# A change to a kernel

A Trainium2 kernel in raw Bass. Each change is traced through the code before it is run; then its result is given, and at the end why.

## The inputs

From the reference program:

~~~python
D_MODEL = 2048
BATCH = 1
SEQ = 256
DEPTH = 1
DEC_BATCH = 1
DEC_SEQ = 256
PAST_LEN = 128
RET_HEADS = 8
RET_DK = 128
RET_DV = 128
RET_QK = RET_HEADS * RET_DK
RET_WIDTH = RET_HEADS * RET_DV
CHUNK = 128
DIFF_HEADS = 8
DIFF_DQK = 64
DIFF_DV = 128
DIFF_QK = DIFF_HEADS * 2 * DIFF_DQK
DIFF_WIDTH = DIFF_HEADS * DIFF_DV
Q_BLOCK = 128
MIX_WIDTH = RET_WIDTH + DIFF_WIDTH
P_IN = 2 * RET_QK + 2 * RET_WIDTH + 2 * DIFF_QK + DIFF_WIDTH
PEER_HEADS = 8
PEER_NKEYS = 128
PEER_N = PEER_NKEYS * PEER_NKEYS
PEER_QDIM = 256
PEER_TOPK = 16
TOKEN_BLOCK = 128
EPS = 1e-6
kernel_name = "hybrid_retention_diffattn_peer_encoder"
_drawn_inputs = setup_inputs
def setup_inputs(seed: int = 0) -> dict:
    key = jax.random.key(seed)
    ks = jax.random.split(key, 32)
    f32 = jnp.float32
    nrm = lambda k, shape, s: jax.random.normal(k, shape, f32) * s
    base_logit = jnp.log(2.0 ** (5.0 + jnp.arange(RET_HEADS, dtype=f32)) - 1.0)
    return {
        "x_prompt": nrm(ks[0], (BATCH, SEQ, D_MODEL), 1.0),
        "x_sample": nrm(ks[1], (DEC_BATCH, DEC_SEQ, D_MODEL), 1.0),
        "c_prompt": nrm(ks[2], (BATCH, D_MODEL), 1.0),
        "c_sample": nrm(ks[3], (DEC_BATCH, D_MODEL), 1.0),
        "ada_w": nrm(ks[4], (DEPTH, D_MODEL, 6 * D_MODEL), 0.5 * D_MODEL ** -0.5),
        "ada_b": nrm(ks[5], (DEPTH, 6 * D_MODEL), 0.02),
        "mix_pre_w": 1.0 + nrm(ks[6], (DEPTH, D_MODEL), 0.02),
        "mix_post_w": 1.0 + nrm(ks[7], (DEPTH, D_MODEL), 0.02),
        "ffn_pre_w": 1.0 + nrm(ks[8], (DEPTH, D_MODEL), 0.02),
        "ffn_post_w": 1.0 + nrm(ks[9], (DEPTH, D_MODEL), 0.02),
        "w_in": nrm(ks[10], (DEPTH, D_MODEL, P_IN), D_MODEL ** -0.5),
        "w_out": nrm(ks[11], (DEPTH, MIX_WIDTH, D_MODEL), MIX_WIDTH ** -0.5),
        "ret_decay_fwd": base_logit[None] + nrm(ks[12], (DEPTH, RET_HEADS), 0.1),
        "ret_decay_bwd": base_logit[None] + nrm(ks[13], (DEPTH, RET_HEADS), 0.1),
        "ret_gn_w": 1.0 + nrm(ks[14], (DEPTH, RET_WIDTH), 0.02),
        "diff_lambda_q1": nrm(ks[15], (DEPTH, DIFF_DQK), 0.1),
        "diff_lambda_k1": nrm(ks[16], (DEPTH, DIFF_DQK), 0.1),
        "diff_lambda_q2": nrm(ks[17], (DEPTH, DIFF_DQK), 0.1),
        "diff_lambda_k2": nrm(ks[18], (DEPTH, DIFF_DQK), 0.1),
        "diff_subln_w": 1.0 + nrm(ks[19], (DEPTH, DIFF_DV), 0.02),
        "peer_w_query": nrm(ks[20], (DEPTH, D_MODEL, PEER_HEADS * PEER_QDIM), D_MODEL ** -0.5),
        "peer_sub_keys": nrm(ks[21], (DEPTH, PEER_HEADS, 2, PEER_NKEYS, PEER_QDIM // 2), (PEER_QDIM // 2) ** -0.5),
        "peer_u": nrm(ks[22], (DEPTH, PEER_N, D_MODEL), D_MODEL ** -0.5),
        "peer_v": nrm(ks[23], (DEPTH, PEER_N, D_MODEL), D_MODEL ** -0.5),
    }
def setup_inputs(seed=0):
    import zlib
    import numpy as np
    out = dict(_drawn_inputs(seed))
    spreads = {}
    factors = {'ffn_post_w': 8.0, 'ret_gn_w': 2.908}
    for name, (base, spread) in spreads.items():
        noise = np.random.default_rng([zlib.crc32(name.encode()), seed]).standard_normal(out[name].shape)
        drawn = base * np.exp(spread * noise) if base else spread * noise
        out[name] = __import__('jax').numpy.asarray(drawn.astype(out[name].dtype))
    for name, factor in factors.items():
        out[name] = (out[name] * factor).astype(out[name].dtype)
    return out
~~~

## The kernel

This version passes the check below. Parts that the changes do not touch are left out, as marked.

~~~python
import math
import numpy as np
P = 128
D = 2048
KD = D // P
SEQ = 256
GROUPS = 2
TPG = SEQ // P
NT = GROUPS * TPG
T = NT * P
HEADS = 8
QUARTERS = (0, 16, 48, 88, 128)
DQK = 64
MODS = 6
NB = 512
# ... lines 16 to 30 left out
LAM_INIT = 0.8 - 0.6 * math.exp(-0.3 * 0)
PEER_HEADS = 8
NKEYS = 128
TOPK = 16
SLOTS = PEER_HEADS * TOPK
# ... lines 36 to 43 stand in the diff
S8 = 8
NSB = NKEYS // S8
VW = 256
# ... lines 47 to 53 stand in the diff
EARLY = 15
# ... lines 55 to 64 stand in the diff
    ORDER += [("up", b) for b in range(max(EARLY, S8 * _s + 1), min(S8 * _s + S8 + 1, NKEYS))]
    ORDER += [("down", VG * _s + g) for g in range(VG)]
GATHERS = [[] for _ in range(UNITS + 1)]
for _n in range(DOTS):
    GATHERS[DOT0 + _n * (TURN - 1 - DOT0) // DOTS].append(_n)
    GATHERS[TURN + 3 + _n * (UNITS - TURN - 4) // DOTS].append(DOTS + _n)
def products_by(group):
    return (group + 1) * TABLE_UNITS * 3 * KD // NGROUP
HALF_AT = [next(n for n in range(NGROUP) if products_by(n) >= j * 3 * KD + 2 * KD) for j in range(TABLE_UNITS)]
DONE_AT = [next(n for n in range(NGROUP) if products_by(n) >= (j + 1) * 3 * KD) for j in range(TABLE_UNITS)]
def slots_of(turn):
    return [(0, S8, S8 + 1)[turn]] + list(range(1, S8))
# ... lines 77 to 84 stand in the diff
    from concourse import mybir
    from contextlib import ExitStack
    f32, i32, u32, f32r = mybir.dt.float32, mybir.dt.int32, mybir.dt.uint32, mybir.dt.float32r
    ALU, ACT, AX = mybir.AluOpType, mybir.ActivationFunctionType, mybir.AxisListType.X
    ds = bass.ds
    with ExitStack() as ctx:
        def sbuf(name, shape, dtype=f32):
            return ctx.enter_context(nc.sbuf_tensor("sb_" + name, shape, dtype))
        def semaphore(name):
            return ctx.enter_context(nc.semaphore(name))
# ... lines 95 to 97 left out
        X0, H0, M0, W0 = (sum(sizes[:n]) for n in range(4))
        big_x, big_h, big_m, big_w = (arena[:, a:a + n] for a, n in zip((X0, H0, M0, W0), sizes))
        small = sbuf("small", [P, 11264])
        def placed(name, at, shape, dtype=f32):
            return nc.alloc_sbuf_tensor_at("sb_" + name, shape, dtype, offset=base + 4 * at)
        def rounded(name, at, shape):
            return placed(name, at, shape, f32r)
        ret_out = sbuf("ret_out", [P, 8 * P])
        tops = sbuf("tops", [P, PIECE])
        ident = sbuf("ident", [P, P])
        cols = sbuf("cols", [P, 96])
        tiny = sbuf("tiny", [P, 512])
        SM = sum(sizes)
        x_sb = big_x[:, :].rearrange("p (t d) -> p t d", t=NT)
        h_hi = rounded("h_hi", H0, [P, KD, T])
        h_lo = rounded("h_lo", M0, [P, KD, T])
        w_raw = placed("w_raw", W0, [P, 2, WT])
# ... lines 115 to 119 left out
        def carver(arena):
            at = [0]
            def take(n):
                at[0] += n
                assert at[0] <= arena.shape[1], at[0]
                return arena[:, at[0] - n:at[0]]
            return take
        take = carver(small)
# ... lines 128 to 142 left out
        take = carver(small[:, 5 * D:])
# ... lines 144 to 146 left out
        half_ring = [big_w[:, a:a + 2 * WT].rearrange("p (k n) -> p k n", n=NB) for a in (4 * WT, 0, 2 * WT)]
# ... lines 148 to 151 left out
        mix_lo = rounded("mix_lo", M0, [P, KD, T])
        post1_sb = small[:, 2 * D:3 * D]
        gate1_sb = [small[:, (4 - g) * D:(5 - g) * D] for g in range(GROUPS)]
        x_t = [placed(f"x_t{t}", SM + a, [P, D])[:, :] for t, a in enumerate((2 * D, 0, D, 5 * D))]
# ... lines 156 to 158 left out
        take = carver(big_w[:, 6 * WT + 2 * T:6 * WT + 4 * T])
# ... lines 160 to 163 left out
        h2_t = placed("h2_t", M0, [P, KD, T])
        LOOP = D
        h2x = placed("h2x", X0, [P, D])[:, :]
        raw_ring = placed("raw_ring", X0 + LOOP, [P, RAW, D])
        raw_lo = rounded("raw_lo", X0 + LOOP, [P, RAW, D])
        h2a = o_sb[:, 0, :]
        WQ0, WQ1, WQ2, WQ3 = H0 + D, H0 + 2 * D, W0, H0 + 3 * D
        wq_first = [placed(f"wq_first{m}", W0 + 4096 + m * D, [P, KD, P]) for m in range(2)]
        wq_ring = [placed(f"wq_ring{n}", a, [P, KD, P]) for n, a in enumerate((WQ0, WQ1, WQ2, WQ3))]
        hot = placed("hot", H0 + D, [P, 4, 2, GROUP, NKEYS])
        by_slot = placed("by_slot", H0 + D + 4 * 2 * GROUP * NKEYS, [P, 3, ND])
        gather_ring = placed("gather_ring", H0 + D, [P, GRING, D])
        y_t = placed("y_t", M0, [P, KD, ND])
        acc_a = placed("acc_a", M0 + KD * ND, [P, D])[:, :]
        acc_x = placed("acc_x", W0, [P, D])[:, :]
# ... lines 179 to 186 stand in the diff
        eidx_last = take(SLOTS).bitcast(u32)
# ... lines 188 to 209 stand in the diff
        onehot = take(NT * 256).rearrange("p (t k i) -> p t k i", t=NT, k=TOPK)
        slot_keys = take(2 * NT * SLOTS).rearrange("p (m t s) -> p m t s", m=2, t=NT)
        gates = take(NT * SLOTS).rearrange("p (t s) -> p t s", t=NT)
        gates_e = take(NT * SLOTS).rearrange("p (t s) -> p t s", t=NT)
# ... lines 214 to 217 left out
        sums = take(NT * PEER_HEADS)
        at = W0 + LOOP
        post2_sb = placed("post2_sb", at, [P, D])[:, :]
        gate2_sb = [placed(f"gate2_sb{g}", at + (1 + g) * D, [P, D])[:, :] for g in range(GROUPS)]
        last_x = [placed(f"last_x{t}", a, [P, D])[:, :] for t, a in enumerate((at + 3 * D, at + 4 * D, H0 + D, H0 + 2 * D))]
        def kept(b):
            if b < 5:
                return acc_a[:, b * ND:(b + 1) * ND]
            if b < 6:
                return acc_x[:, 0:ND]
            if b < 10:
                return early_w[:, b, :]
            if b < 14:
                return acc_x[:, (b - 9) * ND:(b - 8) * ND]
            return gelu_sb[:, b % 2, :]
        take = carver(tiny)
# ... lines 234 to 250 left out
        iota = sbuf("iota", [P, NKEYS])
# ... lines 252 to 266 left out
        take = carver(ret_out)
# ... lines 268 to 272 left out
        psum = ctx.enter_context(nc.psum_tensor("ps_all", [P, 8 * NB], f32))
        def bank(i):
            return psum[:, i * NB:(i + 1) * NB]
# ... lines 276 to 286 left out
        S = {n: semaphore("s_" + n) for n in names}
        block = ctx.enter_context(nc.Block())
        def wait(eng, name, value):
            if not isinstance(value, int) or value > 0:
                eng.wait_ge(S[name], value)
        def wait_alone(eng, name, value):
            wait(eng, name, value)
# ... lines 294 to 299 left out
        def _(sp):
            sp.dma_start(silu_c, ct).then_inc(S["consts"], 16)
            sp.dma_start(silu_r, c_rows).then_inc(S["consts"], 16)
            sp.dma_start(ident[:, :], ident_c).then_inc(S["consts"], 16)
            sp.dma_start(iota[:, :], iota_c).then_inc(S["consts"], 16)
            sp.dma_start(cols_in[0:2 * KD, :], ada_b[0, 0:2 * D].rearrange("(c p) -> c p", p=P)).then_inc(S["consts"], 16)
            sp.dma_start(cols_in[2 * KD:N_COLS, :], rows).then_inc(S["consts"], 16)
# ... lines 307 to 448 left out
            def unit_load(k):
                kind, n = ORDER[k]
                rows_ = u_t[n] if kind == "up" else v_t[n // VG, n % VG]
# ... lines 452 to 457 left out
            for a in range(XG):
                sp.dma_start(h2x[a * XT:(a + 1) * XT, :], o_sb[P - XT:P, NT - 1, :]).then_inc(S["h2x_in"], 16)
# ... lines 460 to 462 left out
            sp.wait_ge(S["h2x_in"], 16 * XG)
# ... lines 464 to 476 left out
            def stage_store(n, quarters=(0,)):
                sp.wait_ge(S["g_ev"], PER_STAGE * (n + 1))
                if n < NSTAGE - 1:
                    sp.dma_start(g_d[n], stage[n % 2][:, :, :].rearrange("p i c -> p (i c)")).then_inc(S[f"g_out{n % 2}"], 16)
                    return
                for q in quarters:
# ... lines 483 to 494 stand in the diff
                    unit_load(k + RAW)
            for k in range(PRE - 1):
# ... lines 497 to 505 stand in the diff
                    next_load(PRE + DONE_AT.index(n))
                if n % PER_STAGE == PER_STAGE - 1:
# ... lines 508 to 527 stand in the diff
                        sp.dma_start(gate2_sb[g], mod_d[g:g + 1, 5 * D:6 * D].partition_broadcast(P)).then_inc(S["fin_in"], 16)
                    for t in range(2):
                        sp.dma_start(last_x[t], x1_d[t * P:(t + 1) * P, :]).then_inc(S["last_in"], 16)
            sp.wait_ge(S["gr_used"], 2 * DOTS)
            for t in range(2, NT):
# ... lines 533 to 538 left out
        def _(pe):
            mm = nc.tensor.matmul
            def ada_half(n):
# ... lines 542 to 544 left out
                for k in range(KD // 2):
                    kk = n % 2 * KD // 2 + k
                    last = mm(bank(j % 2)[0:GROUPS, :], silu_c[:, kk * GROUPS:(kk + 1) * GROUPS], half_ring[n % 3][:, k, :],
                              start=kk == 0, stop=kk == KD - 1)
                last.then_inc(S["half_done"], 1)
            def row_transposes(j):
                pe.wait_ge(S["ada_ev"], 2 * j + 1)
                for v in range(4):
                    last = nc.tensor.transpose(bank(3)[:, v * GROUPS:(v + 1) * GROUPS], mod_row[:, v * P:(v + 1) * P],
                                               ident[0:GROUPS, 0:GROUPS])
# ... lines 555 to 564 left out
            nc.tensor.transpose(bank(3)[:, 0:N_COLS], cols_in[0:N_COLS, :], ident[0:N_COLS, 0:N_COLS]).then_inc(S["colsT"], 1)
# ... lines 566 to 596 left out
            def project(h, n):
                wait(pe, "w_low", 8 * h + n + 1)
                r = n % 2
                if n < 4:
                    wait(pe, "gate", 4 * (h - 1) + n + 1)
                    first = isinstance(h, int) and h == 0 and n == 0
# ... lines 603 to 735 left out
            nc.tensor.transpose(bank(0)[0:GROUPS * LATE, 0:P], late_all[:, 0:GROUPS * LATE], ident[:, :]).then_inc(S["late_t"], 1)
            nc.tensor.transpose(bank(1)[:, 0:3 * KD], rows2, ident[0:3 * KD, 0:3 * KD]).then_inc(S["late_t"], 1)
# ... lines 738 to 812 left out
            def up_product(k, b, i, place, r):
                acc = bank(r[1])[:, 0:ND]
# ... lines 815 to 817 left out
                if i < 2 * KD:
                    kk, part = i // 2, h2_lo if i % 2 else h2_hi
                    last = mm(acc, raw_hi[:, r[0], kk * P:(kk + 1) * P], part[:, kk, :], start=i == 0, stop=False)
# ... lines 821 to 825 left out
                kk = i - 2 * KD
                last = mm(acc, raw_lo[:, place, kk * P:(kk + 1) * P], h2_hi[:, kk, :], start=False, stop=kk == KD - 1)
                if kk == KD - 1:
                    last.then_inc(S["un_done"], 1)
            def up_unit(k, b, place, r):
                for i in range(3 * KD):
                    up_product(k, b, i, place, r)
# ... lines 833 to 843 left out
            for v, src in enumerate((slot_keys[:, 0], slot_keys[:, 1], gates)):
                for t in range(NT - 1):
                    last = nc.tensor.transpose(bank(4 + v)[:, t * P:(t + 1) * P], src[:, 1 + t, :], ident[:, :])
            last.then_inc(S["bs_t"], 1)
            for i in range(2 * KD, 3 * KD):
                up_product(PRE - 1, PRE - 1, i, (PRE - 1) % RAW, ((PRE - 1) % 2, (PRE - 1) % 2))
            pe.wait_ge(S["bs_ev"], 1)
# ... lines 851 to 857 stand in the diff
                for i in range(products_by(n - 1), products_by(n)):
                    b = PRE + i // (3 * KD)
                    up_product(b, b, i % (3 * KD), b % RAW, (b % 2, b % 2))
            for b in range(PRE + TABLE_UNITS, EARLY):
                early_unit(b)
            pe.wait_ge(S["g_ev"], NGROUP)
            def down_unit(k, s, g, place, r, slots):
                wait(pe, "un_hi", k + 1)
                wait(pe, "w_lo", S8 * s + S8)
                wait(pe, "y_ev", VG * s + g - 1)
                accs = [bank(2 + 2 * (g % 2) + c)[:, 0:ND] for c in range(2)]
                for c in range(2):
                    for e in range(S8):
                        v = raw_hi[:, r, e * VW + c * P:e * VW + (c + 1) * P]
                        mm(accs[c], v, w_hi[:, slots[e], :], start=e == 0, stop=False)
                        last = mm(accs[c], v, w_lo[:, slots[e], :], start=False, stop=False)
                last.then_inc(S["un_half"], 1)
                wait(pe, "un_lo", k + 1)
                for c in range(2):
                    for e in range(S8):
                        last = mm(accs[c], raw_lo[:, place, e * VW + c * P:e * VW + (c + 1) * P], w_hi[:, slots[e], :],
                                  start=False, stop=e == S8 - 1)
                last.then_inc(S["un_done"], 1)
            def super_block(s, turn, ups):
                at = 1 + 2 * S8 * turn
                for j in range(ups):
                    up_unit(1 + 2 * S8 * s + j, S8 * s + 1 + j, (at + j) % RAW, ((at + j) % 2, (1 + j) % 2))
                for g in range(VG):
                    j = ups + g
                    down_unit(1 + 2 * S8 * s + j, s, g, (at + j) % RAW, (at + j) % 2, slots_of(turn))
            for k in range(EARLY, 1 + 4 * S8):
                kind, n = ORDER[k]
                if kind == "up":
# ... lines 891 to 893 left out
            with pe.Fori(0, (NSB - 4) // 3) as i:
                for turn in range(3):
                    super_block(3 * i + 2 + turn, (2 + turn) % 3, S8)
            super_block(NSB - 2, (NSB - 2) % 3, S8)
            super_block(NSB - 1, (NSB - 1) % 3, S8 - 1)
            pe.wait_ge(S["y_ev"], NKEYS)
            for t, (at, n) in enumerate(STORES):
                y0 = 4 * NB * (t % 2)
# ... lines 902 to 914 stand in the diff
            acti = nc.scalar.activation
            act.wait_ge(S["consts"], 96)
            acti(silu_e, silu_c, ACT.Exp, scale=-1.0).then_inc(S["silu_e"], 1)
            acti(silu_re, silu_r, ACT.Exp, scale=-1.0).then_inc(S["silu_e"], 1)
            act.wait_ge(S["lg_e"], 1)
            acti(lg_t[0], lg_t[0], ACT.Exp, scale=-1.0).then_inc(S["lg_e"], 1)
            act.wait_ge(S["lg_e"], 3)
            acti(lam_dot[:, 0:2], lam_dot[:, 0:2], ACT.Exp).then_inc(S["lg_e"], 1)
            act.wait_ge(S["colsT"], 1)
            acti(bias1, bank(3)[:, 0:2 * KD].rearrange("p (r k) -> p r k", r=2), ACT.Copy)
            acti(cols[:, PRE1:SUB + 1], bank(3)[:, 2 * KD:N_COLS], ACT.Copy).then_inc(S["cols_ev"], 1)
            def row_evacuate(j):
                act.wait_ge(S["half_done"], 2 * j + 2)
                wait(act, "row_t", j)
                acti(mod_row, bank(j % 2)[0:GROUPS, :], ACT.Copy).then_inc(S["ada_ev"], 1)
                act.wait_ge(S["row_t"], j + 1)
                wait(act, "mod_b", j - 1)
                acti(raw1[:, j % 2], bank(3)[:, 0:4 * GROUPS].rearrange("p (r c g) -> p r c g", r=2, c=2), ACT.Copy)\
                    .then_inc(S["ada_ev"], 1)
            def modulate(*ns):
                for n in ns:
# ... lines 936 to 942 left out
                    for g in range(GROUPS):
                        last = acti(h_tmp[:, n % 2, g * SEQ:(g + 1) * SEQ], bank(4 + n % 4)[:, g * SEQ:(g + 1) * SEQ], ACT.Identity,
                                    scale=scale1[:, k, g:g + 1], bias=shift1[:, k, g:g + 1])
                    last.then_inc(S["h_tmp"], 1)
                    act.wait_ge(S["h_tmp"], n + 1)
                    acti(h_hi[:, k, :], h_tmp[:, n % 2, :], ACT.Copy).then_inc(S["h_high"], 1)
            row_evacuate(0)
            for t in range(NT):
                act.wait_ge(S["x_in"], 16 * NT)
                wait(act, "sumsq", t)
                acti(psum[:, 4 * NB:8 * NB], x_sb[:, t, :], ACT.Square, accum_out=ss_x[:, t:t + 1]).then_inc(S["sumsq"], 1)
# ... lines 954 to 960 left out
            def split_high(h, n):
# ... lines 962 to 964 left out
                acti(w_high[:, n % 2, 0:w], w_raw[:, n % 2, 0:w], ACT.Copy).then_inc(S["w_high"], 1)
            def decay_exp(a):
                act.wait_ge(S["dlog"], a + 1)
                wait(act, "ret_pd", 2 * a)
                acti(decay_tab, decay_log, ACT.Exp).then_inc(S["dtab"], 1)
            def evacuate(h, n):
# ... lines 971 to 974 left out
                if n < 4:
                    wait(act, "ret_s" if n < 2 else "dif_s", 2 * h if n < 2 else 4 * h)
                    dst = (k_t, q_t, dk_t, dq_t)[n]
                    acti(dst, bank(n), ACT.Copy, scale=P ** -0.5 if n == 0 else 1.0).then_inc(S["proj_ev"], 1)
                else:
# ... lines 980 to 986 left out
                    acti(e_g[:, t, :], v[:, 1, :], ACT.Exp, scale=-1.0).then_inc(S["proj_ev"], 1)
            def soft_exp(a, u):
                wait(act, "dif_m", 4 * a + u // TPG * TPG + 2)
                for m in range(2):
                    last = acti(soft[:, u, m, :], soft[:, u, m, :], ACT.Exp, bias=nmax[:, u, m:m + 1],
                                accum_out=esum[:, u, m:m + 1])
# ... lines 993 to 1002 left out
            def out_evacuate(a, w):
# ... lines 1004 to 1006 left out
                scale = sub_w if w else cols[:, ds(GN + a, 1)]
                acti(mix_out_sb[:, w, :], bank(4 + w), ACT.Copy, scale=scale).then_inc(S["out_te"], 1)
# ... lines 1009 to 1057 left out
            def wo_high(b, half):
# ... lines 1059 to 1061 left out
                acti(w_high[:, half, :], w_raw[:, half, :], ACT.Copy).then_inc(S["w_high"], 1)
            def mix_high(w):
# ... lines 1064 to 1066 left out
                acti(mix_hi[:, ks, :], mix_t[:, ks, :], ACT.Copy).then_inc(S["mix_hi"], 1)
# ... lines 1068 to 1086 left out
            for w in range(2):
                k = w * HEADS + a
                act.wait_ge(S["out_t"], 2 * a + w + 1)
                acti(mix_t[:, k, :], bank(4 + w), ACT.Copy, scale=sub_w if w else cols[:, GN + a:GN + a + 1]).then_inc(S["out_te"], 1)
                act.wait_ge(S["out_te"], 2 * a + w + 1)
                acti(mix_hi[:, k, :], mix_t[:, k, :], ACT.Copy).then_inc(S["mix_hi"], 1)
            for b in range(D // WOC):
                if b + 1 < D // WOC:
                    wo_high(b + 1, 0)
                for t in range(NT):
                    act.wait_ge(S["wo_mm"], b * NT + t + 1)
                    wait(act, "o_sq", b * NT + t - 3)
                    acti(junk_o[:, t, :], bank(4 * (b % 2) + t)[:, 0:WOC], ACT.Square, accum_out=ss_part[:, t, b:b + 1]).then_inc(S["o_sq"], 1)
                if b + 1 < D // WOC:
                    wo_high(b + 1, 1)
            def x1_square(t):
                act.wait_ge(S["x1"], t + 1)
                acti(x_t[t], o_sb[:, t, :], ACT.Square, accum_out=ss_x[:, 4 + t:5 + t]).then_inc(S["x1_sq"], 1)
            def h2_evacuate(t, kks):
                for kk in kks:
                    act.wait_ge(S["h2tr"], 4 * t + kk + 1)
                    for j in range(4):
                        k = 4 * kk + j
                        last = acti(h2_t[:, k, t * P:(t + 1) * P], bank(4 * (t % 2) + kk)[:, j * P:(j + 1) * P], ACT.Identity,
                                    scale=scale2_cols[:, t // TPG, k:k + 1], bias=shift2_cols[:, t // TPG, k:k + 1])
# ... lines 1112 to 1117 left out
            def query_evacuate(hd, m):
                wait(act, "q_mm", 2 * hd + m + 1)
                wait(act, "sc_mm", 2 * (hd - 1) + m + 1)
                acti(qt_sb[:, m, :], bank(m), ACT.Copy).then_inc(S["q_ev"], 1)
            def unit_high(k):
# ... lines 1123 to 1125 left out
                acti(raw_hi[:, k % 2, :], raw_ring[:, k % RAW, :], ACT.Copy).then_inc(S["un_hi"], 1)
            def up_gelu(k, b):
                wait(act, "un_done", k + 1)
                if b >= EARLY:
                    wait(act, "w_lo", b - 1)
                acti(kept(b) if b < EARLY else gelu_sb[:, b % 2, :], bank(b % 2)[:, 0:ND], ACT.Gelu).then_inc(S["gelu"], 1)
            def w_high_part(b):
# ... lines 1133 to 1143 stand in the diff
                    query_evacuate(hd, m)
                if hd == 0:
                    acti(h2_hi[:, :, :], h2_t[:, :, D0:D0 + ND], ACT.Copy).then_inc(S["h2_hi"], 1)
                if hd == 5:
                    unit_high(0)
                    unit_high(1)
            for k in range(PRE - 1):
                unit_high(k + 2)
                up_gelu(k, k)
                if k == 2:
                    act.wait_ge(S["gl_in"], 1)
                    acti(gates_e, gates_e, ACT.Exp).then_inc(S["gl_exp"], 1)
            unit_high(PRE + 1)
            act.wait_ge(S["bs_t"], 1)
            acti(by_slot[:, :, :], psum[:, 4 * NB:7 * NB].rearrange("p (v n) -> p v n", v=3)[:, :, 0:ND], ACT.Copy).then_inc(S["bs_ev"], 1)
            up_gelu(PRE - 1, PRE - 1)
            act.wait_ge(S["xe_in"], 32 * XG)
            for n in range(NGROUP):
                table_out(n)
                if n in HALF_AT:
                    unit_high(PRE + HALF_AT.index(n) + 2)
                if n in DONE_AT:
                    up_gelu(PRE + DONE_AT.index(n), PRE + DONE_AT.index(n))
            for q in range(4):
                act.wait_ge(S[f"g_quarter{q}"], 16)
            unit_high(EARLY)
            up_gelu(EARLY - 2, EARLY - 2)
            for b in range(4):
                w_high_part(b)
            unit_high(EARLY + 1)
            for b in range(4, S8):
                w_high_part(b)
            up_gelu(EARLY - 1, EARLY - 1)
            w_high_part(S8)
            for k in range(EARLY + 1, UNITS):
                if k + 1 < UNITS:
                    unit_high(k + 1)
                if ORDER[k - 1][0] == "up":
                    up_gelu(k - 1, ORDER[k - 1][1])
                    w_high_part(ORDER[k - 1][1])
                if k == EARLY + VG:
                    act.wait_ge(S["un_done"], EARLY + VG)
                    for b in range(S8 + 1, EARLY):
# ... lines 1187 to 1193 stand in the diff
                    act.wait_ge(S["yt_done"], t)
                    act.wait_ge(S["sq_done"], t)
                y = psum[:, 4 * NB * ((t - 1) % 2):4 * NB * ((t - 1) % 2 + 1)] if t else acc_a
                acti(gather_ring[:, 2, :], y, ACT.Square, accum_out=ss_out[:, t:t + 1]).then_inc(S["sq_done"], 1)
        @block.vector
        def _(dve):
            vec = nc.vector
            chain = [0]
            def link(ins):
                chain[0] += 1
                ins.then_inc(S["dve"], 1)
                dve.wait_ge(S["dve"], chain[0])
# ... lines 1206 to 1246 left out
            for n in range(2):
                last = vec.tensor_tensor_reduce(out=lam_in[:, 2 * n, :], in0=lam_in[:, 2 * n, :], in1=lam_in[:, 2 * n + 1, :],
                                                scale=1.0, scalar=0.0, op0=ALU.mult, op1=ALU.add, accum_out=lam_dot[:, n:n + 1])
# ... lines 1250 to 1259 left out
            for t in range(NT):
                vec.tensor_scalar(diag1[:, t, :], ident[:, :], rstd_x[:, t:t + 1], None, ALU.mult).then_inc(S["diag"], 1)
# ... lines 1262 to 1269 left out
            def dot_piece(n):
# ... lines 1271 to 1274 left out
                vec.tensor_tensor_reduce(out=piece, in0=piece, in1=silu_a[:, 1, :], scale=1.0, scalar=0.0, op0=ALU.mult,
                                         op1=ALU.add, accum_out=dots1[:, j, r, 1:2]).then_inc(S["pc_used"], 1)
# ... lines 1277 to 1303 left out
            def dif_soft(a, u, link):
# ... lines 1305 to 1312 left out
                vec.tensor_reduce(nmax[:, units, m], soft[:, units, m, :], axis=AX, op=ALU.max, negate=True).then_inc(S["dif_m"], 1)
# ... lines 1314 to 1351 left out
            def late_piece(n, w, silu, place, part, used):
                half, c = n % 2, n // 2
                wait(dve, f"col_in{place}", part + (16 * DOT_PIECES // 3 if place < 3 else 0))
                wait(dve, "col_used", used)
                vec.tensor_tensor_reduce(out=products, in0=w, in1=silu[0], scale=1.0, scalar=0.0, op0=ALU.mult, op1=ALU.add,
                                         accum_out=mod_part[:, half, 0, c:c + 1]).then_inc(S["col_a"], 1)
                wait(dve, "col_a", used + 1)
                vec.tensor_tensor_reduce(out=w, in0=w, in1=silu[1], scale=1.0, scalar=0.0, op0=ALU.mult, op1=ALU.add,
                                         accum_out=mod_part[:, half, 1, c:c + 1]).then_inc(S["col_used"], 1)
            def late_pieces(h, pieces):
                for n in pieces:
                    half, place = n % 2, n % 4
# ... lines 1364 to 1462 left out
            def o_root(first):
                tiles = slice(first, first + 2)
                dve.wait_ge(S["o_sq"], LAST * NT + first + 2)
# ... lines 1466 to 1474 left out
            def x1_root(first):
                dve.wait_ge(S["x1_sq"], first + 2)
                root(slice(4 + first, 6 + first), rstd_x[:, 4 + first:6 + first])
                for t in range(first, first + 2):
                    wait(dve, "h2tr", 4 * (t - 1))
                    vec.tensor_scalar(diag[:, t % 2, :], ident[:, :], rstd_x[:, 4 + t:5 + t], None, ALU.mult).then_inc(S["diag"], 1)
# ... lines 1481 to 1492 left out
            for t in range(1, NT):
                for kk in range(2, 4):
                    dve.wait_ge(S["h2tr"], 4 * t + kk + 1)
# ... lines 1496 to 1546 left out
            for hd in range(PEER_HEADS):
                route_head(hd)
                if hd == 0:
                    dve.wait_ge(S["h2_hi"], 1)
                    vec.tensor_tensor(h2_lo[:, :, :], h2_t[:, :, D0:D0 + ND], h2_hi[:, :, :].bitcast(f32), ALU.subtract)\
# ... lines 1552 to 1560 left out
            by_head, by_head_e = (a.rearrange("p t (h k) -> p (t h) k", k=TOPK) for a in (gates, gates_e))
            heads_all = [P, NT * PEER_HEADS, TOPK]
            vec.tensor_tensor(by_head_e, by_head, by_head[:, :, 0:1].to_broadcast(heads_all), ALU.subtract).then_inc(S["gl_in"], 1)
# ... lines 1564 to 1568 left out
            link(vec.tensor_tensor(hot_d, last_f[:, 1].unsqueeze(3).to_broadcast(pairs),
                                   iota16.unsqueeze(1).unsqueeze(1).to_broadcast(pairs), ALU.is_equal))
            link(vec.tensor_tensor(hot_d, hot_d, last_f[:, 0].unsqueeze(2).to_broadcast(pairs), ALU.mult))
            vec.tensor_reduce(slot_keys[:, 1, :, hd * TOPK:SLOTS], hot_d, axis=AX, op=ALU.add).then_inc(S["dec_d"], 1)
            unit_low(4)
            dve.wait_ge(S["gl_exp"], 1)
            link(vec.tensor_reduce(sums, by_head_e, axis=AX, op=ALU.add))
            link(vec.reciprocal(sums, sums))
            vec.tensor_tensor(by_head, by_head_e, sums.unsqueeze(2).to_broadcast(heads_all), ALU.mult).then_inc(S["gl_fin"], 1)
            dve.wait_ge(S["gl_fin"], 1)
            vec.tensor_copy(gates_a, gates[:, 0, :])
            unit_low(5)
            dve.wait_ge(S["dec"], PEER_HEADS)
# ... lines 1582 to 1612 stand in the diff
                                  w_hi[:, slot_of(b), :].bitcast(f32), ALU.subtract).then_inc(S["w_lo"], 1)
            def y_add(k, v):
                wait(dve, "un_done", k + 1)
                g = v % VG
                pair = psum[:, (2 + 2 * (g % 2)) * NB:(4 + 2 * (g % 2)) * NB].rearrange("p (c n) -> p c n", c=2)[:, :, 0:ND]
                y = y_t[:, 2 * g:2 * g + 2, :]
                if v < VG:
                    vec.tensor_copy(y, pair).then_inc(S["y_ev"], 1)
                else:
                    wait(dve, "y_ev", v - VG + 1)
# ... lines 1623 to 1643 stand in the diff
            for b in range(4, S8):
                if b % 2 == 0:
                    w_low_part(b - 4)
                    w_low_part(b - 3)
                up_gate(b)
            for b in range(4, S8):
                w_low_part(b)
            unit_low(EARLY + 1)
            up_gate(S8)
            w_low_part(S8)
            for k in range(EARLY + 1, UNITS + 1):
                kind, n = ORDER[k - 1]
                if kind == "up":
# ... lines 1657 to 1661 left out
                if kind == "up":
                    w_low_part(n)
                if EARLY + 1 < k < EARLY + 2 + EARLY - S8 - 1:
                    up_gate(k - EARLY - 2 + S8 + 1)
                if k == EARLY + VG:
                    for b in range(S8 + 1, EARLY):
                        w_low_part(b)
                for n in GATHERS[k]:
                    dot(n) if n < DOTS else accumulate(n)
                if k == TURN + 2:
# ... lines 1672 to 1678 stand in the diff
                link(vec.tensor_tensor(gate2_sb[g], gate2_sb[g], post2_sb, ALU.mult))
            dve.wait_ge(S["last_in"], 16 * NT)
            for t in range(NT):
                if t:
                    dve.wait_ge(S["yt_done"], t)
                y = psum[:, 4 * NB * ((t - 1) % 2):4 * NB * ((t - 1) % 2 + 1)] if t else acc_a
# ... lines 1685 to 1693 left out
        def _(pool):
# ... lines 1695 to 1732 left out
            def link(ins):
                steps[0] += 1
                ins.then_inc(S["pool"], 1)
                pool.wait_ge(S["pool"], steps[0])
            for hd in range(PEER_HEADS):
# ... lines 1738 to 1741 left out
                for m in range(2 if hd < PEER_HEADS - 1 else 1):
                    link(nc.gpsimd.tensor_tensor(onehot, part_f[:, m].unsqueeze(3).to_broadcast(pairs),
                                                 iota16.unsqueeze(1).unsqueeze(1).to_broadcast(pairs), ALU.subtract))
                    link(nc.gpsimd.tensor_scalar(onehot, onehot, 0.0, None, ALU.is_equal))
                    link(nc.gpsimd.tensor_tensor(onehot, onehot, top_if[:, m].unsqueeze(2).to_broadcast(pairs), ALU.mult))
# ... lines 1747 to 1749 left out
                pool.sem_inc(S["dec"], 1)
            pool.wait_ge(S["g_mm"], NGROUP)
            pool.wait_ge(S["g_hot"], NGROUP)
            pool.wait_ge(S["g_fin"], 1)
# ... lines 1754 to 1764 stand in the diff
def constants():
    s = np.arange(P)[:, None]
    rel = np.arange(384)[None, :] - P - s
    dist = np.stack([np.maximum(rel, 0), np.maximum(-rel, 0)], 1).astype(np.float32)
# ... lines 1769 to 1772 left out
    return {"ident": np.eye(P, dtype=np.float32), "dist": dist, "alibi": alibi,
            "iota": np.tile(np.arange(NKEYS, dtype=np.float32), (P, 1))}
def lay_out(i):
    w_in = i["w_in"][0].reshape(KD, P, 7, HEADS, P)
    rq, rk, rv, rg, dq, dk, dv = (w_in[:, :, n] for n in range(7))
    def blocks(w, n):
        return w.reshape(KD, P, w.shape[1] // n, n).transpose(2, 1, 0, 3)
    shift_w, scale_w = (i["ada_w"][0][:, n * D:(n + 1) * D].reshape(D, KD // 2, 2 * P) for n in range(2))
    a = {
# ... lines 1782 to 1785 left out
        .reshape(2, KD // 2, P, ROW_BLOCKS, NB).transpose(3, 0, 2, 1, 4).reshape(HALVES, P, KD // 2, NB),
# ... lines 1787 to 1790 left out
        "rows": np.concatenate([i["mix_pre_w"][0].reshape(KD, P), i["ret_gn_w"][0].reshape(HEADS, P), i["diff_subln_w"]], 0),
# ... lines 1792 to 1804 left out
def kernel(**inputs):
# ... lines 1806 to 1819 left out
    g_d = nc.dram_tensor("table_scratch", (NSTAGE, P, NKEYS * STAGE), mybir.dt.float32).ap()
# ... lines 1821 to 1824 left out
~~~

## The check

Each version is built for the chip and then run in the instruction-level simulator with its race detector on. The run must end, and the outputs must be finite and agree with the reference within bounds. A version can fail by a data race, a semaphore race, a deadlock, NaN or inf, wrong values, a read of memory that it has not written, or a refusal by the build. The simulator fills memory that was never written with NaN and refuses most reads of bytes that still belong to an earlier tile. The race detector takes semaphore waits and drains, with what follows from them, as order. Queue order serves between TensorE's matmuls and transposes, except in the row-tile case below; on another engine it does not order a compute instruction's write after an earlier compute instruction's read, whatever the distance. It also counts as data races, when nothing orders them, two engines on one PSUM bank and 32-partition quadrant, reads included; two matmuls from different row tiles of one tiling mode into one bank and quadrant; and two Pool instructions in which different Q7 cores both read or both write the same 16 partitions, the cores being counted from each operand's start partition. A wait on an engine's compute instruction covers its earlier compute instructions. Most reads of SBUF or PSUM bytes last written under another tensor's name are refused, padding included.

## Change 1, to the kernel above

~~~diff
--- before.py
+++ after.py
@@ -36,8 +36,9 @@
 WOC = 256
 RSQRT_MAGIC = 0x5F3759DF
 LOWEST = -3.0e38
-XT = 32
+XT = 40
 XG = P // XT
+XP = XG * XT
 D0 = P
 ND = T - P - XT
 STORES = ((0, P), (P, P), (2 * P, ND - 2 * P))
@@ -47,7 +48,7 @@
 VG = D // VW
 RAW = 3
 GRING = 3
-XSLOTS = SLOTS // XG
+XSLOTS = -(-SLOTS // XG)
 DOTS = SLOTS + XSLOTS
 UNITS = 2 * NKEYS
 TURN = 134
@@ -55,10 +56,11 @@
 PRE = 6
 TABLE_UNITS = 7
 GROUP = 4
-NGROUP = ND // GROUP
-STAGE = 44
+STAGE = 43
 NSTAGE = ND // STAGE
-PER_STAGE = STAGE // GROUP
+PER_STAGE = -(-STAGE // GROUP)
+NGROUP = NSTAGE * PER_STAGE
+QUAD = 4
 DOT0 = 17
 ORDER = [("up", b) for b in range(EARLY)] + [("down", g) for g in range(VG)]
 for _s in range(1, NSB):
@@ -77,8 +79,11 @@
 def slot_of(b):
     return slots_of(b // S8 % 3)[b % S8]
 def slot_at(n):
-    m, j = n // 5, n % 5
-    return (True, 4 * m + j) if j < 4 else (False, SLOTS + m)
+    m, j = n // 4, n % 4
+    return (True, 3 * m + j) if j < 3 and n < DOTS - 1 else (False, SLOTS + m)
+def group_at(n):
+    c = n % PER_STAGE * GROUP
+    return n // PER_STAGE, c, min(GROUP, STAGE - c)
 def build_program(nc, x, ct, c_rows, ada_w, ada_wd, ada_wt, ada_b, rows, w_t, w_v, w_o, w_q, keys_t, decay, lams, post1, pre2, post2,
                   u_t, v_t, u_tab, v_tab, ident_c, dist_c, alibi_c, iota_c, out, mod_d, silu_d, mix_d, g_d, x1_d):
     import concourse.bass as bass
@@ -179,8 +184,8 @@
         h2_hi = rounded("h2_hi", W0 + LOOP, [P, KD, ND])
         h2_lo = rounded("h2_lo", W0 + LOOP + KD * ND, [P, KD, ND])
         at = W0 + LOOP + 2 * KD * ND
-        g_ring = placed("g_ring", at, [P, 2, NSTAGE, 2 * STAGE])
-        gelu_sb = placed("gelu_sb", at + 4 * ND, [P, 2, ND])
+        g_ring = placed("g_ring", at, [P, 2, NSTAGE, QUAD * STAGE])
+        gelu_sb = placed("gelu_sb", at + 2 * QUAD * ND, [P, 2, ND])
         take = carver(placed("route_a", at, [P, D // 2]))
         top_if = take(2 * NT * TOPK).rearrange("p (m t k) -> p m t k", m=2, t=NT)
         part_f = take(2 * NT * TOPK).rearrange("p (m t k) -> p m t k", m=2, t=NT)
@@ -188,22 +193,21 @@
         pair_id = take(2 * SLOTS).rearrange("p (t s) -> p t s", t=2)
         last_f = take(2 * NT * TOPK).rearrange("p (m t k) -> p m t k", m=2, t=NT)
         gate2_bias, gate2_rows = take(P)[0:GROUPS * KD, :], take(P)[0:GROUPS * KD, :]
-        at += 6 * ND
-        take = carver(placed("kept", at, [P, 512]))
+        at += (2 * QUAD + 2) * ND
+        take = carver(placed("kept", M0 + KD * ND + D, [P, 5 * P]))
         eidx_a = take(SLOTS).bitcast(u32)
         gates_a = take(SLOTS)
         eidx_x = take(XSLOTS).bitcast(u32)
         gates_x = take(XSLOTS)
         hid_all = take(DOTS)
-        pick_x = take(XT)
-        at = SM + D
         raw_hi = rounded("raw_hi", at, [P, 2, D])
         at += 2 * D
         w_hi = rounded("w_hi", at, [P, S8 + 2, ND])
         w_lo = rounded("w_lo", at + (S8 + 2) * ND, [P, S8 + 2, ND])
         early_w = placed("early_w", at + (S8 + 2) * ND, [P, S8 + 2, ND])
         stage = [placed(f"stage{n}", a, [P, NKEYS, STAGE]) for n, a in enumerate((at, M0))]
-        take = carver(placed("route_b", at, [P, 7 * D // 2]))
+        pick_x = placed("pick_x", at + 2 * (S8 + 2) * ND, [P, P])[:, :]
+        take = carver(placed("route_b", at, [P, 2 * (S8 + 2) * ND]))
         qt_sb = take(2 * T).rearrange("p (m t) -> p m t", m=2)
         masked = take(NT * 256).rearrange("p (t j) -> p t j", t=NT)
         cand = take(NT * 256).rearrange("p (t j) -> p t j", t=NT)
@@ -483,12 +487,12 @@
                     i = slice(QUARTERS[q], QUARTERS[q + 1])
                     sp.dma_start(g_d[n, :, i.start * STAGE:i.stop * STAGE], stage[n % 2][:, i, :].rearrange("p i c -> p (i c)"))\
                         .then_inc(S[f"g_quarter{q}"], 16)
-            def g_load(p):
-                if 2 * p in QUARTERS:
-                    sp.wait_ge(S[f"g_quarter{QUARTERS.index(2 * p)}"], 16)
-                wait(sp, "gated", 2 * p - 2)
-                sp.dma_start(g_ring[:, p % 2, :, :], g_d[:, :, 2 * p * STAGE:(2 * p + 2) * STAGE].rearrange("n j c -> j n c"))\
-                    .then_inc(S[f"g_in{p % 2}"], 16)
+            def g_load(q):
+                if QUAD * q in QUARTERS:
+                    sp.wait_ge(S[f"g_quarter{QUARTERS.index(QUAD * q)}"], 16)
+                wait(sp, "gated", QUAD * (q - 1))
+                sp.dma_start(g_ring[:, q % 2, :, :], g_d[:, :, QUAD * q * STAGE:QUAD * (q + 1) * STAGE].rearrange("n j c -> j n c"))\
+                    .then_inc(S[f"g_in{q % 2}"], 16)
             def next_load(k):
                 sp.wait_ge(S["un_done"], k + 1)
                 if k + RAW < UNITS:
@@ -497,9 +501,10 @@
                 next_load(k)
             sp.wait_ge(S["g_fin"], 1)
             for a in range(XG):
-                part, cols_ = slice(a * XT, (a + 1) * XT), slice(a * XSLOTS, (a + 1) * XSLOTS)
-                sp.dma_start(eidx_x[part, :], eidx_last[P - XT:P, cols_]).then_inc(S["xe_in"], 16)
-                sp.dma_start(gates_x[part, :], gates[P - XT:P, NT - 1, cols_]).then_inc(S["xe_in"], 16)
+                first, end = a * XSLOTS, min((a + 1) * XSLOTS, SLOTS)
+                part, place, slots = slice(a * XT, (a + 1) * XT), slice(0, end - first), slice(first, end)
+                sp.dma_start(eidx_x[part, place], eidx_last[P - XT:P, slots]).then_inc(S["xe_in"], 16)
+                sp.dma_start(gates_x[part, place], gates[P - XT:P, NT - 1, slots]).then_inc(S["xe_in"], 16)
             next_load(PRE - 1)
             for n in range(NGROUP):
                 if n in DONE_AT:
@@ -508,20 +513,18 @@
                     stage_store(n // PER_STAGE)
             for n in range(NSTAGE - 1):
                 sp.wait_ge(S[f"g_out{n % 2}"], 16 * (n // 2 + 1))
-            for p in range(2):
-                g_load(p)
+            g_load(0)
+            g_load(1)
             stage_store(NSTAGE - 1, (1, 2, 3))
             g_load(2)
             next_load(EARLY - 2)
-            for p in range(3, 5):
-                g_load(p)
             for k in range(EARLY - 1, UNITS):
                 kind, n = ORDER[k]
                 next_load(k)
-                if k in (14, 17, 19, 22):
-                    g_load((14, 17, 19, 22).index(k) + 5)
-                if kind == "up" and n >= EARLY and n % 2 and n + 3 < NKEYS:
-                    g_load((n + 3) // 2)
+                if k in (EARLY - 1, EARLY + 5):
+                    g_load((EARLY - 1, EARLY + 5).index(k) + 3)
+                if kind == "up" and n >= EARLY and n % QUAD == QUAD - 1 and n + 1 + QUAD < NKEYS:
+                    g_load((n + 1) // QUAD + 1)
                 if kind == "up" and n == NKEYS - 1:
                     sp.dma_start(post2_sb, post2.partition_broadcast(P)).then_inc(S["fin_in"], 16)
                     for g in range(GROUPS):
@@ -851,7 +854,7 @@
             for n in range(NGROUP):
                 wait(pe, "g_hot", n + 1)
                 wait(pe, "g_ev", n - 3)
-                for x in range(GROUP):
+                for x in range(group_at(n)[2]):
                     last = mm(bank(4 + n % 4)[:, x * P:(x + 1) * P], hot[:, n % 4, 1, x, :], hot[:, n % 4, 0, x, :],
                               start=True, stop=True)
                 last.then_inc(S["g_mm"], 1)
@@ -902,13 +905,17 @@
                 if t == 2:
                     pe.wait_ge(S["zs"], 2)
                     pe.wait_ge(S["sq_done"], 2)
-                for kk in range(KD):
-                    last = nc.tensor.transpose(psum[0:n, y0 + kk * P:y0 + (kk + 1) * P], y_t[:, kk, at:at + n], ident[:, :])
-                if t == 2:
                     pe.wait_ge(S["pick_x"], 1)
                     pe.wait_ge(S["gr_used"], 2 * DOTS)
                     for b in range(4):
-                        last = mm(psum[n:P, y0 + b * NB:y0 + (b + 1) * NB], pick_x, acc_x[:, b * NB:(b + 1) * NB], start=True, stop=True)
+                        rows = psum[:, y0 + b * NB:y0 + (b + 1) * NB]
+                        mm(rows, pick_x[0:P // 2, :], acc_x[0:P // 2, b * NB:(b + 1) * NB], start=True, stop=False)
+                        for kk in range(4 * b, 4 * b + 4):
+                            mm(psum[0:n, y0 + kk * P:y0 + (kk + 1) * P], y_t[:, kk, at:at + n], ident[:, :], start=False, stop=False)
+                        last = mm(rows, pick_x[P // 2:XP, :], acc_x[P // 2:XP, b * NB:(b + 1) * NB], start=False, stop=True)
+                else:
+                    for kk in range(KD):
+                        last = nc.tensor.transpose(psum[0:n, y0 + kk * P:y0 + (kk + 1) * P], y_t[:, kk, at:at + n], ident[:, :])
                 last.then_inc(S["yt_done"], 1)
         @block.scalar
         def _(act):
@@ -1133,11 +1140,11 @@
                 wait(act, "gated", b + 1)
                 acti(w_hi[:, slot_of(b), :], kept(b) if b < EARLY else gelu_sb[:, b % 2, :], ACT.Copy).then_inc(S["w_hi"], 1)
             def table_out(n):
-                if n % PER_STAGE == 0:
-                    wait(act, f"g_out{n // PER_STAGE % 2}", 16 * (n // PER_STAGE // 2))
+                s, c, g = group_at(n)
+                if c == 0:
+                    wait(act, f"g_out{s % 2}", 16 * (s // 2))
                 wait(act, "g_mm", n + 1)
-                c = n % PER_STAGE * GROUP
-                acti(stage[n // PER_STAGE % 2][:, :, c:c + GROUP], bank(4 + n % 4).rearrange("p (x i) -> p i x", x=GROUP), ACT.Copy)\
+                acti(stage[s % 2][:, :, c:c + g], bank(4 + n % 4)[:, 0:g * NKEYS].rearrange("p (x i) -> p i x", x=g), ACT.Copy)\
                     .then_inc(S["g_ev"], 1)
             for hd in range(PEER_HEADS):
                 for m in range(2):
@@ -1187,7 +1194,8 @@
                         w_high_part(b)
                 if k == TURN:
                     act.wait_ge(S["gr_used"], DOTS)
-                    acti(hid_all, hid_all, ACT.Gelu).then_inc(S["hid_gelu"], 1)
+                    acti(hid_all[:, 0:SLOTS], hid_all[:, 0:SLOTS], ACT.Gelu)
+                    acti(hid_all[0:XP, SLOTS:DOTS], hid_all[0:XP, SLOTS:DOTS], ACT.Gelu).then_inc(S["hid_gelu"], 1)
             act.wait_ge(S["gr_used"], 2 * DOTS)
             for t in range(NT):
                 if t:
@@ -1582,31 +1590,36 @@
             dve.wait_ge(S["dec_d"], 1)
             for n, t in enumerate((0, NT - 1)):
                 link(vec.scalar_tensor_tensor(pair_id[:, n, :], slot_keys[:, 0, t, :], float(NKEYS), slot_keys[:, 1, t, :], ALU.mult, ALU.add))
+            link(vec.tensor_scalar(gates_x, iota[:, 0:XSLOTS], 0.0, None, ALU.mult))
+            vec.tensor_copy(eidx_x, gates_x)
             vec.tensor_copy(eidx_a, pair_id[:, 0, :])
             vec.tensor_copy(eidx_last, pair_id[:, 1, :]).then_inc(S["g_fin"], 1)
             unit_low(6)
             dve.wait_ge(S["bs_ev"], 1)
             for n in range(NGROUP):
                 wait(dve, "g_mm", n - 3)
-                shape = [P, GROUP, NKEYS]
-                vec.tensor_tensor(hot[:, n % 4, 0, :, :], iota[:, :].unsqueeze(1).to_broadcast(shape),
-                                  by_slot[:, 0, n * GROUP:(n + 1) * GROUP].unsqueeze(2).to_broadcast(shape), ALU.is_equal)
-                for x in range(GROUP):
-                    c = n * GROUP + x
-                    last = vec.tensor_scalar(hot[:, n % 4, 1, x, :], iota[:, :], by_slot[:, 1, c:c + 1], by_slot[:, 2, c:c + 1],
-                                             ALU.is_equal, ALU.mult)
+                s, c, g = group_at(n)
+                c += s * STAGE
+                shape = [P, g, NKEYS]
+                vec.tensor_tensor(hot[:, n % 4, 0, 0:g, :], iota[:, :].unsqueeze(1).to_broadcast(shape),
+                                  by_slot[:, 0, c:c + g].unsqueeze(2).to_broadcast(shape), ALU.is_equal)
+                for x in range(g):
+                    last = vec.tensor_scalar(hot[:, n % 4, 1, x, :], iota[:, :], by_slot[:, 1, c + x:c + x + 1],
+                                             by_slot[:, 2, c + x:c + x + 1], ALU.is_equal, ALU.mult)
                 last.then_inc(S["g_hot"], 1)
                 if n == 3:
                     unit_low(PRE + 1)
                 for j in range(TABLE_UNITS):
                     if n == min(HALF_AT[j] + 4, NGROUP - 1):
                         unit_low(PRE + j + 2)
-            vec.tensor_reduce(pick_x, ident[:, :].rearrange("p (a j) -> p j a", a=XG), axis=AX, op=ALU.add).then_inc(S["pick_x"], 1)
+            link(vec.tensor_scalar(pick_x, ident[:, :], 0.0, None, ALU.mult))
+            vec.tensor_reduce(pick_x[:, P - XT:P], ident[:, 0:XP].rearrange("p (a j) -> p j a", a=XG), axis=AX, op=ALU.add)\
+                .then_inc(S["pick_x"], 1)
             def up_gate(b):
                 wait(dve, "gelu", b + 1)
-                wait(dve, f"g_in{b // 2 % 2}", 16 * (b // 4 + 1))
+                wait(dve, f"g_in{b // QUAD % 2}", 16 * (b // (2 * QUAD) + 1))
                 value = (kept(b) if b < EARLY else gelu_sb[:, b % 2, :]).rearrange("p (n c) -> p n c", n=NSTAGE)
-                vec.tensor_tensor(value, value, g_ring[:, b // 2 % 2, :, b % 2 * STAGE:(b % 2 + 1) * STAGE], ALU.mult).then_inc(S["gated"], 1)
+                vec.tensor_tensor(value, value, g_ring[:, b // QUAD % 2, :, b % QUAD * STAGE:(b % QUAD + 1) * STAGE], ALU.mult).then_inc(S["gated"], 1)
             def w_low_part(b):
                 wait(dve, "w_hi", b + 1)
                 vec.tensor_tensor(w_lo[:, slot_of(b), :], kept(b) if b < EARLY else gelu_sb[:, b % 2, :],
@@ -1623,21 +1636,23 @@
                     vec.tensor_tensor(y, pair, y, ALU.add).then_inc(S["y_ev"], 1)
             def dot(n):
                 own, c = slot_at(n)
-                if n % 5 == 4 and n < 5:
+                rows = slice(0, P if own else XP)
+                if n == 3:
                     dve.wait_ge(S["h2x_in"], 16 * XG)
                 wait(dve, f"gr_in{n % GRING}", 16 * (n // GRING + 1))
-                ring = gather_ring[:, n % GRING, :]
-                vec.tensor_tensor_reduce(out=ring, in0=ring, in1=h2a if own else h2x, scale=1.0, scalar=0.0,
-                                         op0=ALU.mult, op1=ALU.add, accum_out=hid_all[:, c:c + 1]).then_inc(S["gr_used"], 1)
+                ring = gather_ring[rows, n % GRING, :]
+                vec.tensor_tensor_reduce(out=ring, in0=ring, in1=h2a if own else h2x[rows, :], scale=1.0, scalar=0.0,
+                                         op0=ALU.mult, op1=ALU.add, accum_out=hid_all[rows, c:c + 1]).then_inc(S["gr_used"], 1)
             def accumulate(n):
                 own, c = slot_at(n - DOTS)
+                rows = slice(0, P if own else XP)
                 wait(dve, f"gr_in{n % GRING}", 16 * (n // GRING + 1))
-                ring, acc = gather_ring[:, n % GRING, :], acc_a if own else acc_x
-                if n - DOTS in (0, 4):
-                    vec.tensor_scalar(acc, ring, hid_all[:, c:c + 1], None, ALU.mult).then_inc(S["gr_used"], 1)
+                ring, acc = gather_ring[rows, n % GRING, :], (acc_a if own else acc_x)[rows, :]
+                if n - DOTS in (0, 3):
+                    vec.tensor_scalar(acc, ring, hid_all[rows, c:c + 1], None, ALU.mult).then_inc(S["gr_used"], 1)
                 else:
                     wait(dve, "gr_used", n)
-                    vec.scalar_tensor_tensor(acc, ring, hid_all[:, c:c + 1], acc, ALU.mult, ALU.add).then_inc(S["gr_used"], 1)
+                    vec.scalar_tensor_tensor(acc, ring, hid_all[rows, c:c + 1], acc, ALU.mult, ALU.add).then_inc(S["gr_used"], 1)
             for b in range(4):
                 up_gate(b)
             unit_low(EARLY)
@@ -1672,7 +1687,7 @@
                     dve.wait_ge(S["hid_gelu"], 1)
                     dve.wait_ge(S["xe_in"], 32 * XG)
                     vec.tensor_tensor(hid_all[:, 0:SLOTS], hid_all[:, 0:SLOTS], gates_a, ALU.mult).then_inc(S["hid_w"], 1)
-                    vec.tensor_tensor(hid_all[:, SLOTS:DOTS], hid_all[:, SLOTS:DOTS], gates_x, ALU.mult).then_inc(S["hid_w"], 1)
+                    vec.tensor_tensor(hid_all[0:XP, SLOTS:DOTS], hid_all[0:XP, SLOTS:DOTS], gates_x[0:XP, :], ALU.mult).then_inc(S["hid_w"], 1)
                     dve.wait_ge(S["hid_w"], 2)
             dve.wait_ge(S["fin_in"], 16 * (1 + GROUPS))
             for g in range(GROUPS):
@@ -1754,11 +1769,12 @@
             pool.wait_ge(S["gated"], S8)
             for n in range(2 * DOTS):
                 own, c = slot_at(n % DOTS)
-                if n == 4:
+                rows = slice(0, P if own else XP)
+                if n == 3:
                     pool.wait_ge(S["xe_in"], 32 * XG)
                 wait(pool, "gr_used", n - GRING + 1)
-                pool.indirect_dma_start(out=gather_ring[:, n % GRING, :], out_offset=None, in_=u_tab if n < DOTS else v_tab,
-                                        in_offset=bass.IndirectOffsetOnAxis(ap=eidx_a[:, c:c + 1] if own else eidx_x[:, c - SLOTS:c - SLOTS + 1], axis=0))\
+                pool.indirect_dma_start(out=gather_ring[rows, n % GRING, :], out_offset=None, in_=u_tab if n < DOTS else v_tab,
+                                        in_offset=bass.IndirectOffsetOnAxis(ap=eidx_a[:, c:c + 1] if own else eidx_x[rows, c - SLOTS:c - SLOTS + 1], axis=0))\
                     .then_inc(S[f"gr_in{n % GRING}"], 16)
 _INS = ["x", "ct", "c_rows", "ada_w", "ada_wd", "ada_wt", "ada_b", "rows", "w_t", "w_v", "w_o", "w_q", "keys_t", "decay", "lams", "post1", "pre2", "post2",
         "u_t", "v_t", "u_tab", "v_tab", "ident", "dist", "alibi", "iota"]
~~~

### Trace

**Step 1. Hunks in order.**
- Constants: XT 40, XG 3, XP 120, ND 512-128-40 = 344, XSLOTS 43, DOTS 171, STAGE 43, NSTAGE 8, PER_STAGE 11, NGROUP 88, QUAD 4.
- `slot_at` takes 3+1 turns. `group_at` gives stage, column and width.
- `g_ring`, `gelu_sb`, `kept`, `raw_hi`, `w_hi`, `w_lo`, `stage`, `pick_x` and `route_b` get new places.
- SP: `g_load` by four rows, the `xe_in` copies, the load schedule.
- PE: ragged table groups. The last store becomes an accumulation in banks 0-3.
- ACT: `table_out` and the `hid_all` Gelu.
- DVE: zeroing of `gates_x` and `eidx_x`, hot groups, `pick_x`, `up_gate`, dots and accumulates on 120 rows.
- Pool: gathers on `rows`.

**Step 2. Slots.** n=0,1,2 give own 0..2 and n=3 gives 128. n=167 gives 128+41. n=168 and 169 give own 126 and 127. For n=170, `n < DOTS - 1` is false, so it gives 128+42=170. All 128+43 columns come once. The first foreign slot is n=3, where both `dot` and Pool wait, and `n - DOTS in (0, 3)` initialises both accumulators. GATHERS indices end at 17+115=132 and 137+117=254, inside TURN and UNITS.

**Step 3. Foreign columns.** a=0 copies slots 0..42, a=1 43..85 and a=2 86..127. The last is 42 wide, so column 42 of rows 80..119 gets no copy. Is it unwritten? `link(vec.tensor_scalar(gates_x, iota[:, 0:XSLOTS], 0.0, ...))` and the copy to `eidx_x` zero it first under the same name. They precede the `g_fin` increment on which SP waits. Index 0 is a valid row and gate 0 removes its term. `xe_in` reaches 2·3·16 = 96 = 32·XG.

**Step 4. `kept` at M0+5504+2048 = M0+7552, 640 long.** It takes 128+128+43+43+171 = 513. It ends at M0+8192, inside the old `h2_t`, so can a query matmul still read there? The first write, `gates_a`, follows `gl_exp`. ACT issues that after `up_gelu(2, 2)`, which waits `un_done` 3. Those are PE products that follow the h2 split and, as `acc_a` at M0+5504 already needs, the queries; the PE lines in between are left out. Kept gelus in `acc_a` reach 5·344=1720 < 2048, and `stage[1]` ends at M0+5504. No collision there.

**Step 5. W region.** `at` = W0+2048+11008 = W0+13056. `g_ring` is 2·8·172 = 2752, which equals 2·QUAD·ND. `gelu_sb` adds 688, so `raw_hi` starts at W0+16496 and the next base is W0+20592. `w_hi` and `w_lo` end at W0+27472 and `pick_x` at W0+27600. WT is 2048 from the `half_ring` shape; the region sizes themselves are left out. `raw_hi` and what follows leave the SM+D base.

`route_b` shrinks to 6880. The printed takes sum to 6176 and four lines are left out, so its fit is not shown.

`early_w[6]` begins 3440+6·344 = 5504 past the base, exactly where `stage[0]` ends. By the printed takes, it now also covers `gates[:, 3]`. That tile is read by the `bs_t` transposes and the `xe_in` copies. ACT waits both before `up_gelu(6)`, so the overwrite is ordered.

**Step 6. Table groups.** Group 10 has c=40 and width 3, group 11 opens stage 1, group 87 is (7, 40, 3). The hot slice, the matmul count and the `bank(...)[:, 0:g * NKEYS]` read agree. `by_slot` index s·43+c reaches 343. `table_out` waits `g_out1` 16·3 at stage 7. `stage_store` waits `g_ev` 11(n+1). Banks 4..7 rotate under `g_ev` n-3 as before.

**Step 7. `g_load` order.** Quarter starts 0, 16, 48, 88 are multiples of four, at q=0, 4, 12, 22. Loads 0 and 1 go first. Load 2 waits `gated` 4, which needs only load 0. At k=14 load 3 waits `gated` 8: DVE needs load 1, `w_hi` 1..4 and unit 15, which was loaded at `next_load(12)`. At k=20 load 4 waits `gated` 12. DVE meets that at its k=19 with `up_gate(11)`, and units through 23 are loaded by then.

Up 15 issues load 5 on `gated` 16, and up 119 issues load 31 on `gated` 120. A middle one, up 19, issues load 6 on `gated` 20, with rows 16..19 from load 4 present. The slot reused by q was last read for row 4(q-1)-1, so the wait is exact. `up_gate(8)` waits `g_in0` 32, met by loads 0 and 2. No cycle.

**Step 8. 120-row work.** Rows 0..119 of `h2x` come from three 40-row copies. Ring, accumulator and `hid_all` all use `rows`. The ACT Gelu splits own columns on 128 rows from foreign ones on 120, and the second increment covers the first. Rows 120..127 of `acc_x` are never read. Start partitions are all 0.

**Step 9. `pick_x`.** The zeroing is linked, then the reduce writes columns 88..127: row p selects column 88 + p mod 40 for p < 120. Columns 0..87 stay zero, so the pick matmul gives zero on partitions 0..87.

**Step 10. Last store.** Order per bank: `pick_x[0:P // 2, :]` with start=True over 128 partitions; four K=128 matmuls into partitions 0..87, start=False; then `pick_x[P // 2:XP, :]`, K=56 from partition 64. Values: the start clears and sets all four quadrants. y times the identity is then added to zero, and the M=88 write leaves partitions 88..95 alone. The sums are right. ACT and DVE read t=3 from banks 0-3 after `yt_done` 3.

Are the two halves a row-tile race? They sit at row tiles 0 and 64 of the 64-row mode and write one bank and all quadrants. The Trainium skill's PSUM page says different row tiles must not access one bank at the same time. Here four full-height matmuls stand between them. Each uses all rows, is in another tiling mode, and is in queue order with both halves, so order follows from the first half through them to the second. The adjacent pair, second half of bank b and first half of bank b+1, is in different banks. A detector that compared the halves pairwise without that chain would report it.

**Step 11. Waits moved ahead.** `pick_x` and `gr_used` 2·DOTS now precede the t=2 transposes. DVE reaches both without the third store, so no deadlock.

**Step 12. Weighing.** Indices, loads, lifetimes and values close. The riskiest new access is the second half-height pick matmul into a bank that the first half wrote. It is closed by the full-height `mm(psum[0:n, ...], y_t[...], ident[:, :], start=False...)` between them. A data race there is the chief alternative; the `route_b` size is a lesser one. The forecast is a pass.

Verdict before the run: it passes the check (chance of passing: 68 in 100).

### Result

The version failed with a data race.

~~~text
PsumBankConflict: PSUM bank conflict (core 0): PE WRITE(ps_all) and the earlier PE WRITE(ps_all) both use PSUM bank 0, partitions 0-31, and nothing orders them: the earlier instruction is PE instruction #18186 and engine PE is only synchronized with PE instructions through #18169. PSUM collision: two Tensor Engine matmuls from different row tiles (stationary operands at SBUF partitions 0 and 64, tiling mode 64x128) write the same PSUM bank quadrant (partitions 0-127 and 0-127) without ordering. The PE array runs different row tiles of one tiling mode concurrently; on trn2 this is NRT error 1004 (PSUM_COLLISION) at 4 or more fp32 columns per matmul and silently wrong sums at 1-2 columns.
Prior Instruction I-10824 :  PE Matmult wait:S[s_gr_used]>=342 out=[dt.float32@ps_all_set:[[4096, 128], [1, 512]]] in=[dt.float32@sb_acc_x_75_set:[[2048, 64], [1, 512]], dt.float32@sb_pick_x_88_set:[[128, 64], [1, 128]]] start_tensor_calc=True stop_tensor_calc=False tile_size=(64, 128) tile_position=(0, 0) 
Current Instruction I-10829 :  PE Matmult out=[dt.float32@ps_all_set:[[4096, 128], [1, 512]]] in=[dt.float32@sb_acc_x_75_set+131072:[[2048, 56], [1, 512]], dt.float32@sb_pick_x_88_set+8192:[[128, 56], [1, 128]]] start_tensor_calc=False stop_tensor_calc=True tile_size=(64, 128) tile_position=(64, 0) 
~~~

## Trying a fix

The message pairs the two pick matmuls of the last store. I-10824 reads `pick_x[0:P // 2, :]`, so K=64 gives tile_size (64, 128) at row 0; I-10829 reads `pick_x[P // 2:XP, :]`, K=56, at row 64. Both write bank 0 on partitions 0-127. PE is synchronized only through #18169, before instruction #18186. Step 10 saw the pair but credited the four full-height matmuls between them with an order that the check does not grant. The change's split of K is the fault, and it recurs in banks 1-3. A repair must put opener and closer in one row tile. K=XP=120 from partition 0 does so, but using both would add the rows twice. Halved pick weights keep the sum, while the opener and closer still cover all 128 partitions.

~~~diff
--- before.py
+++ after.py
@@ -910,8 +910,8 @@
                     for b in range(4):
                         rows = psum[:, y0 + b * NB:y0 + (b + 1) * NB]
-                        mm(rows, pick_x[0:P // 2, :], acc_x[0:P // 2, b * NB:(b + 1) * NB], start=True, stop=False)
+                        mm(rows, pick_x[0:XP, :], acc_x[0:XP, b * NB:(b + 1) * NB], start=True, stop=False)
                         for kk in range(4 * b, 4 * b + 4):
                             mm(psum[0:n, y0 + kk * P:y0 + (kk + 1) * P], y_t[:, kk, at:at + n], ident[:, :], start=False, stop=False)
-                        last = mm(rows, pick_x[P // 2:XP, :], acc_x[P // 2:XP, b * NB:(b + 1) * NB], start=False, stop=True)
+                        last = mm(rows, pick_x[0:XP, :], acc_x[0:XP, b * NB:(b + 1) * NB], start=False, stop=True)
                 else:
                     for kk in range(KD):
@@ -1614,6 +1614,6 @@
                         unit_low(PRE + j + 2)
             link(vec.tensor_scalar(pick_x, ident[:, :], 0.0, None, ALU.mult))
-            vec.tensor_reduce(pick_x[:, P - XT:P], ident[:, 0:XP].rearrange("p (a j) -> p j a", a=XG), axis=AX, op=ALU.add)\
-                .then_inc(S["pick_x"], 1)
+            link(vec.tensor_reduce(pick_x[:, P - XT:P], ident[:, 0:XP].rearrange("p (a j) -> p j a", a=XG), axis=AX, op=ALU.add))
+            vec.tensor_scalar(pick_x, pick_x, 0.5, None, ALU.mult).then_inc(S["pick_x"], 1)
             def up_gate(b):
                 wait(dve, "gelu", b + 1)
~~~

Both pick matmuls now have K=120 from partition 0, in the full-height row tile that the four middle ones use, so queue order serves. Halving is exact outside the subnormals, and the two halves sum to the selected rows. The flags and the written regions stay as they were. The new in-place scaling is held by `link`, and `pick_x` still rises by one. The left-out final reads or a later fault could still fail, but the patch itself adds little risk. Chance of passing: 85 in 100.

The patched version passed the check.

The pass confirms that opener and closer may share the full-height row tile, with the halved weights giving right values; the patched version was not run on a chip. The patch cures the fault and keeps the 40-column tail. It gives up contracting each row once and adds a DVE step. "A repair must put opener and closer in one row tile" is too strong: a semaphore wait between the halves would also order them.

## Why change 1 failed

The check's own text decides: queue order serves between TensorE's matmuls and transposes, "except in the row-tile case below", with no exception for full-height matmuls in between. The Trainium skill's PSUM page likewise leaves synchronization between row tiles to software. Before the change, one pick matmul read all 128 rows of `pick_x` and the transposes were full-height too, so no second row tile arose. Whether the four full-height matmuls would keep the halves apart on a chip is not run.

The trace in hindsight. Step 10 found the exact pair and both row tiles, then closed it wrongly: "Each uses all rows, is in another tiling mode, and is in queue order with both halves, so order follows from the first half through them to the second." That chaining of queue order was assumed. The check also lists "two matmuls from different row tiles of one tiling mode into one bank and quadrant" as a race and makes no exception for other matmuls between them, and the code has no wait or drain between the halves, so the printed lines were enough. Step 10 even stated that a pairwise detector would report it, and step 12 still closed on the in-between matmuls.

The patched version passed with the new table groups, slots and loads in place, and with the accumulation around the four identity matmuls kept, so nothing else in the change failed the check.

Step 8's "Rows 120..127 of `acc_x` are never read" holds only for the foreign accumulation: `kept(5)` and `kept(10)` to `kept(13)` lie in `acc_x` on all 128 partitions and are read there earlier. This has no part in the failure.

To carry over. When two matmuls from different row tiles of one tiling mode write the same PSUM bank and quadrant, as in a split accumulation, look for a semaphore wait or a drain that orders them; full-height matmuls standing between in the queue do not count as order for this checker.
